# A change to a kernel

A Trainium2 kernel in Tile. Each change is traced through the code before it is run; then its result is given, and at the end why.

## The inputs

From the reference program:

~~~python
D_MODEL = 1024
BATCH = 1
SEQ = 256
DEPTH = 1
EPS = 1e-6
D_RNN = D_MODEL
RNN_BLOCKS = 8
RNN_BW = D_RNN // RNN_BLOCKS
CONV_W = 4
LRU_C = 8.0
N_HEADS = 8
HEAD_DIM = 128
D_ATT = N_HEADS * HEAD_DIM
MOBA_BLOCK = 256
MOBA_TOPK = 3
Q_CHUNK = 16
ROPE_DIMS = HEAD_DIM // 4
ROPE_THETA = 500000.0
N_BRANCH = 2
D_BRANCH = D_MODEL
D_IN = 2 * D_RNN + 3 * D_ATT + N_BRANCH * D_MODEL
N_EXPERTS = 32
TOP_K = 4
D_FF = D_MODEL
SWIGLU_LIMIT = 7.0
SWIGLU_ALPHA = 1.702
EXPERT_ROWS = 256
kernel_name = 'hybrid_rglru_moba_moe_adaln'
_drawn_inputs = setup_inputs
def setup_inputs(seed: int = 0) -> dict:
    key = jax.random.key(seed)
    ks = jax.random.split(key, 32)
    f32 = jnp.float32
    L = DEPTH
    def nrm(k, shape, scale):
        return jax.random.normal(k, shape, f32) * scale
    u = jax.random.uniform(ks[13], (L, D_RNN), f32, 0.9, 0.999)
    a0 = u ** (1.0 / LRU_C)
    return {
        'x': nrm(ks[0], (BATCH, SEQ, D_MODEL), 1.0),
        'c': nrm(ks[1], (BATCH, D_MODEL), 1.0),
        'positions': jnp.tile(jnp.arange(SEQ, dtype=jnp.int32)[None, :], (BATCH, 1)),
        'ada_w': nrm(ks[2], (L, D_MODEL, 6 * D_MODEL), 0.5 * D_MODEL ** -0.5),
        'ada_b': nrm(ks[3], (L, 6 * D_MODEL), 0.01),
        'norm1_g': 1.0 + nrm(ks[4], (L, D_MODEL), 0.02),
        'norm2_g': 1.0 + nrm(ks[5], (L, D_MODEL), 0.02),
        'w_in': nrm(ks[6], (L, D_MODEL, D_IN), D_MODEL ** -0.5),
        'conv_w': nrm(ks[7], (L, CONV_W, D_RNN), CONV_W ** -0.5),
        'conv_b': nrm(ks[8], (L, D_RNN), 0.01),
        'w_rg_a': nrm(ks[9], (L, RNN_BLOCKS, RNN_BW, RNN_BW), RNN_BW ** -0.5),
        'b_rg_a': nrm(ks[10], (L, D_RNN), 0.01),
        'w_rg_x': nrm(ks[11], (L, RNN_BLOCKS, RNN_BW, RNN_BW), RNN_BW ** -0.5),
        'b_rg_x': nrm(ks[12], (L, D_RNN), 0.01),
        'lru_lambda': jnp.log(a0) - jnp.log1p(-a0),
        'q_norm_g': 1.0 + nrm(ks[14], (L, HEAD_DIM), 0.02),
        'k_norm_g': 1.0 + nrm(ks[15], (L, HEAD_DIM), 0.02),
        'b_gate': nrm(ks[16], (L, N_BRANCH, D_MODEL), 0.01),
        'w_branch': nrm(ks[17], (L, N_BRANCH, D_BRANCH, D_MODEL), D_BRANCH ** -0.5),
        'w_out': nrm(ks[18], (L, D_MODEL, D_MODEL), D_MODEL ** -0.5),
        'w_router': nrm(ks[19], (L, D_MODEL, N_EXPERTS), D_MODEL ** -0.5),
        'b_router': nrm(ks[20], (L, N_EXPERTS), 0.01),
        'w_up': nrm(ks[21], (L, N_EXPERTS, D_MODEL, 2 * D_FF), D_MODEL ** -0.5),
        'b_up': nrm(ks[22], (L, N_EXPERTS, 2 * D_FF), 0.01),
        'w_down': nrm(ks[23], (L, N_EXPERTS, D_FF, D_MODEL), D_FF ** -0.5),
        'b_down': nrm(ks[24], (L, N_EXPERTS, D_MODEL), 0.01),
    }
def setup_inputs(seed=0):
    import zlib
    import numpy as np
    out = dict(_drawn_inputs(seed))
    spreads = {}
    factors = {'ada_b': 3.302,
     'norm1_g': 8.0,
     'norm2_g': 13.838,
     'conv_b': 5.976,
     'b_rg_a': 46.395,
     'b_rg_x': 40.402,
     'q_norm_g': 8.0,
     'k_norm_g': 8.0,
     'b_gate': 35.416,
     'b_router': 33.352,
     'b_up': 55.957,
     'b_down': 200.0}
    for name, (base, spread) in spreads.items():
        noise = np.random.default_rng([zlib.crc32(name.encode()), seed]).standard_normal(out[name].shape)
        drawn = base * np.exp(spread * noise) if base else spread * noise
        out[name] = __import__('jax').numpy.asarray(drawn.astype(out[name].dtype))
    for name, factor in factors.items():
        out[name] = (out[name] * factor).astype(out[name].dtype)
    return out
~~~

## The kernel

This version passes the check below. Parts that the changes do not touch are left out, as marked.

~~~python
from contextlib import ExitStack
import concourse.bass as bass
import concourse.tile as tile
from concourse import mybir
F32 = mybir.dt.float32
F32R = mybir.dt.float32r
BF16 = mybir.dt.bfloat16
I32 = mybir.dt.int32
AF = mybir.ActivationFunctionType
ALU = mybir.AluOpType
AX = mybir.AxisListType
ET = mybir.EngineType
PSUM = bass.MemoryType.PSUM
P = 128
D = 1024
S = 256
NT = S // P
KB = D // P
NH = 8
HD = 128
NE = 32
CAP = 64
# ... lines 23 to 25 left out
RING_A = 6
RING_C = 6
BOXES = 8
# ... lines 29 to 83 left out
class Estimate:
# ... lines 85 to 90 left out
    def add(self, name, dur):
# ... lines 92 to 97 left out
def body(ctx, tc, x, smalls, rowv, pos, ada, w_in, w_rg, w_br, w_out, w_router,
# ... lines 99 to 102 left out
    V, A = Timed(nc.vector, est, "dve"), Timed(nc.scalar, est, "act")
    G, T = Timed(nc.gpsimd, est, "pool"), Timed(nc.tensor, est, "pe")
    ctx.enter_context(tc.manual_schedule())
    const = ctx.enter_context(tc.tile_pool(name="const", bufs=1))
    ringA = ctx.enter_context(tc.tile_pool(name="ringA", bufs=1))
    def load(src, h, pool, tag="gran"):
        g = pool.tile([P, 2048], F32, tag=tag, name="gran")
        nc.sync.dma_start(g, src[:, 2048 * h:2048 * h + 2048])
        return g
    fl, fx, fps = (ExitStack() for _ in range(3))
    frX = ctx.enter_context(tc.tile_pool(name="frX", bufs=1))
# ... lines 114 to 122 left out
    nc.scalar.dma_start(rv, bass.AP(tensor=rowv.tensor, offset=rowv.offset, ap=[[0, P], [1, RVW]]))
# ... lines 124 to 129 left out
    G.iota(jp, pattern=[[1, P]], base=0, channel_multiplier=-1, allow_small_or_imprecise_dtypes=True)
    ident = const.tile([P, P], F32, name="ident")
    V.tensor_scalar(ident, jp, 0.0, None, op0=ALU.is_equal)
# ... lines 133 to 141 left out
    V.tensor_scalar(silc, silc, 0.5, None, op0=ALU.mult)
    silr = frC.tile([P, D], F32, name="silr")
    frL = fl.enter_context(tc.tile_pool(name="frL", bufs=1))
# ... lines 145 to 152 left out
    big = ctx.enter_context(tc.tile_pool(name="big", bufs=1, side="right", reuse_waits="tile"))
# ... lines 154 to 175 left out
        def grab(self, name, shape, dt=F32, pools=None):
# ... lines 177 to 211 left out
        at = max([t for t, s in S4.free if s[0] == i], default=0.0)
# ... lines 213 to 222 left out
    PM = Slots(*[(psf, f"mm_{i}") for i in range(4)])
    P1 = Slots(*[(psf, f"ps_{i}") for i in range(4)])
    T4, T1 = [P, 4, S], [P, 512]
    def acopy(o, i):
        A.activation(o, i, AF.Copy)
# ... lines 228 to 252 left out
    held, free_a = [], [f"g{i}" for i in range(RING_A)]
    for g in free_a:
        ringA.tile([P, 2048], F32, tag=g, name="gran")
# ... lines 256 to 285 left out
        if key in held:
# ... lines 287 to 326 left out
    h1h = big.tile([P, KB, S], F32R, tag="b0", name="h1h")
# ... lines 328 to 334 left out
        V.tensor_tensor(h1[k][1], hk, h1[k][0].bitcast(F32), op=ALU.subtract)
# ... lines 336 to 343 left out
        V.tensor_tensor(lo, piece, hi.bitcast(F32), op=ALU.subtract)
# ... lines 345 to 409 left out
        at, end = est.ready, 0.0
# ... lines 411 to 428 left out
        def __init__(self, key, kind, hl, ks=range(KB), end=None, need=None, pre=None, src=PM):
# ... lines 430 to 491 left out
    sel = const.tile([96, NE], BF16, name="sel")
    sel4 = frC.tile([P, NE], F32, name="sel4")
    iota = const.tile([P, CAP], F32, name="iota")
# ... lines 495 to 511 left out
        V.tensor_scalar(t2, t1, 2.0, None, op0=ALU.add)
        V.reciprocal(t2, t2)
        G.tensor_tensor(t1, t1, t2, op=ALU.mult)
        G.tensor_tensor(t2, t1, t1, op=ALU.mult)
# ... lines 516 to 519 left out
        G.tensor_tensor(sp2, sp2, t1, op=ALU.mult)
        G.tensor_scalar(sp2, sp2, 2.0, None, op0=ALU.mult)
        G.tensor_scalar(t0, t0, 0.0, None, op0=ALU.max)
        G.tensor_tensor(sp2, sp2, t0, op=ALU.add)
        G.tensor_scalar(spm4, sp2, -4.0, None, op0=ALU.mult)
        G.tensor_scalar(sp2, sp2, 2.0, None, op0=ALU.mult)
# ... lines 526 to 562 left out
        V.tensor_scalar(maskb, jp, 0.0, NEG, op0=ALU.is_gt, op1=ALU.mult)
        V.tensor_scalar(trib, jp, 0.0, None, op0=ALU.is_gt)
# ... lines 565 to 570 left out
        G.iota(iota, pattern=[[1, CAP]], base=1, channel_multiplier=0, allow_small_or_imprecise_dtypes=True)
# ... lines 572 to 574 left out
    def ada_cols(i):
        pool = i > 3
        for h in range(2):
# ... lines 578 to 582 left out
            for j in range(2):
# ... lines 584 to 591 left out
                else:
                    V.scalar_tensor_tensor(w[:, j, :], w[:, j, :], 1.0, silr, op0=ALU.mult, op1=ALU.mult,
                                           accum_out=mods[:, c + j:c + j + 1])
# ... lines 595 to 628 left out
    def rnn(g, grp):
# ... lines 630 to 647 left out
        for b in range(4):
# ... lines 649 to 651 left out
            T.matmul(pr[:, S:], wrg[g][:, 1, b, :], xc[:, b, :], start=False, stop=True, skip_group_check=True)
            yield "act"
            tha = yield from S2.take("tha", [P, S])
            A.activation(tha, pr[:, :S], AF.Tanh, scale=0.5, bias=hba[:, n:n + 1])
            yield "act"
            A.activation(thx[:, b, :], pr[:, S:], AF.Tanh, scale=0.5, bias=hbx[:, n:n + 1])
# ... lines 658 to 665 left out
        V.scalar_tensor_tensor(a_, a_, 1.0, s_, op0=ALU.add, op1=ALU.mult)
# ... lines 667 to 669 left out
        V.scalar_tensor_tensor(thx, thx, 1.0, xc, op0=ALU.add, op1=ALU.mult)
# ... lines 671 to 679 left out
    def rnn_tail(g):
        yield from wait("sqrt")
        a_, thx, s_ = hs[g]
        V.scalar_tensor_tensor(s_, a_, 1.0, s_, op0=ALU.add, op1=ALU.mult)
        V.memset(s_[:, :, 0:1], 1.0)
        yield "dve"
        V.scalar_tensor_tensor(thx, thx, 0.5, s_, op0=ALU.mult, op1=ALU.mult)
        yield "dve"
        for b in range(4):
            V.tensor_tensor_scan(s_[:, b, :], a_[:, b, :], thx[:, b, :], 0.0, op0=ALU.mult, op1=ALU.add)
# ... lines 690 to 693 left out
    def qk_norm(n, gname, dst, grp):
# ... lines 695 to 698 left out
        for t in range(NT):
            sq = frL.tile([P, 4, HD], BF16, tag="sq", name="sq", bufs=1)
            for j in range(4):
                A.activation(sq[:, j, :], pv[t][:, j, :], AF.Square, accum_out=ssq[:, t, j:j + 1])
            yield "act"
        for t in range(NT):
            rows.append((yield from S2.take("qrow", [P, 4, HD])))
# ... lines 706 to 708 left out
        for t in range(NT):
            V.tensor_tensor(rows[t], pv[t], rq[:, t, :].unsqueeze(2).to_broadcast([P, 4, HD]), op=ALU.mult)
# ... lines 711 to 715 left out
        for t in range(NT):
            ro = frL.tile([P, 2, 4, 2 * HALF], F32, tag="ro", name="ro", bufs=1)
            c2, s2 = (a[:, t] for a in turn[gname])
            G.tensor_tensor(ro[:, 0], rows[t][:, :, :2 * HALF],
                            c2.rearrange("p a b -> p (a b)").unsqueeze(1).to_broadcast([P, 4, 2 * HALF]), op=ALU.mult)
            for hf in range(2):
                G.tensor_tensor(ro[:, 1, :, hf * HALF:(hf + 1) * HALF], rows[t][:, :, (1 - hf) * HALF:(2 - hf) * HALF],
                                s2[:, hf, :].unsqueeze(1).to_broadcast([P, 4, HALF]), op=ALU.mult)
            G.tensor_tensor(rows[t][:, :, :2 * HALF], ro[:, 0], ro[:, 1], op=ALU.add)
            yield "pool"
        dst[n] = yield from S4.take("qk", T4, pools=QKV1 if n else QKV)
        for t in range(NT):
            tp = yield from P1.take("tp", T1)
            for j in range(4):
                T.transpose(tp[:, j * P:(j + 1) * P], rows[t][:, j, :], ident)
# ... lines 731 to 742 left out
    def attend(hp):
# ... lines 744 to 747 left out
        for t in range(NT):
            L = (t + 1) * P
            ps = yield from P1.take("sc", T1)
            for i in range(2):
                h = 2 * (hp % 2) + i
                T.matmul(ps[:, i * S:i * S + L], qT[n][:, h, t * P:(t + 1) * P], kT[n][:, h, :L],
                         start=i == 0, stop=False, skip_group_check=True)
                T.matmul(ps[:, i * S + t * P:i * S + L], identb, maskb, start=False, stop=True, skip_group_check=True)
            yield "dve"
            pr = yield from S2.take("prob", [P, 2, S])
            prs.append(pr)
# ... lines 759 to 763 left out
            for i in range(2):
                A.activation(pr[:, i, :L], sv[:, i, :], AF.Exp, bias=mx[:, i:i + 1], accum_out=sm_[:, i:i + 1])
# ... lines 766 to 773 left out
        for i in range(2):
            h = 2 * (hp % 2) + i
            tp = yield from P1.take("tp", T1)
            T.transpose(tp[:, :P], prs[0][:, i, :P], ident)
            T.transpose(tp[:, P:2 * P], prs[1][:, i, :P], ident)
            T.transpose(tp[:, 2 * P:3 * P], prs[1][:, i, P:], ident)
# ... lines 780 to 789 left out
            while ya[n] is None:
                yield "W"
            c = slice(h * P, (h + 1) * P)
            po = yield from P1.take("po", T1)
            T.matmul(po[:, :S], v_sb[n][:, 0, c], pT[:, :S], start=True, stop=False, skip_group_check=True)
            T.matmul(po[:, P:S], v_sb[n][:, 1, c], pT[:, S:], start=False, stop=True, skip_group_check=True)
# ... lines 796 to 798 left out
            copy(hi, po[:, :S])
            yield "dve"
            V.tensor_tensor(lo, po[:, :S], hi.bitcast(F32), op=ALU.subtract)
            P1.give(po)
# ... lines 803 to 808 left out
    def gelu_mul(g, grp):
# ... lines 810 to 812 left out
        tt = yield from S4.take("tt", T4, pools=(6, 7, frL, frX))
        A.activation(tt, gr_, AF.Square)
        yield "dve"
        A.activation(tt, tt, AF.Copy, scale=0.044715, bias=1.0)
        yield "dve"
        V.tensor_tensor(tt, tt, gr_, op=ALU.mult)
        yield "act"
        A.activation(tt, tt, AF.Tanh, scale=0.7978845608028654)
        yield "dve"
        V.scalar_tensor_tensor(tt, tt, 1.0, gr_, op0=ALU.add, op1=ALU.mult)
# ... lines 823 to 825 left out
        V.scalar_tensor_tensor(tt, tt, 0.5, hrnn[g], op0=ALU.mult, op1=ALU.mult)
# ... lines 827 to 830 left out
        acopy(hi, tt)
        yield "dve"
        V.tensor_tensor(lo, tt, hi.bitcast(F32), op=ALU.subtract)
        S4.give(tt)
# ... lines 835 to 837 left out
    g2b = const.tile([P, 2, 512], F32, name="g2b")
    bup = const.tile([96, 2 * D], BF16, name="bup")
    bdn = const.tile([96, D], BF16, name="bdn")
    S2_SPARE = 6
    def bias3(dst, src, n, *after):
        yield from wait(*after)
        c = n // NE
        while len(S2.free) < S2_SPARE:
            yield "W"
        b0_ = S2.grab("b0", T1)
        b0, bps = b0_[:n], [S2.grab("bp", T1, BF16) for _ in range(3)]
        G.dma_start(b0, src.rearrange("e (c j) -> (e c) j", j=512))
        yield 9.0
        for i in range(3):
            bp = bps[i][:n]
            V.tensor_copy(bp, b0)
            yield "dve"
            if i < 2:
                V.tensor_tensor(b0, b0, bp, op=ALU.subtract)
# ... lines 857 to 862 left out
    wr = frC.tile([P, KB, NE], F32, name="wr")
    crow = frC.tile([P, NE], F32, name="crow")
    def router_prep():
# ... lines 866 to 869 left out
        cb = [S2.grab("cb", [P, 4, P]) for _ in range(2)]
        for k in range(KB):
            G.tensor_copy(cb[k // 4][:, k % 4, :], shift(1, k).to_broadcast([P, P]))
        yield 9.0
        pc = yield from P1.take("rg", T1)
        for k in range(KB):
            T.matmul(pc[:, :NE], cb[k // 4][:, k % 4, :], wr[:, k, :], start=k == 0, stop=k == KB - 1)
        S2.give(*cb)
        yield "dve"
        V.tensor_tensor(crow, pc[:, :NE], rv[:, RV["brouter"][0]:RV["brouter"][1]], op=ALU.add)
        P1.give(pc)
        G.tensor_tensor(wr, wr, A2.unsqueeze(2).to_broadcast([P, KB, NE]), op=ALU.mult)
    def gates(br, g, grp):
        th = yield from S4.take("gate", T4, pools=GATE)
# ... lines 884 to 891 left out
    def zmul(br, g, grp):
        yield from wait(("th", br, g))
        th, m0 = ths[br, g], ths[0, g]
        for h in range(2):
            c = slice(2 * h, 2 * h + 2)
            pz = grp.ps[h].rearrange("p (b s) -> p b s", s=S)
            V.scalar_tensor_tensor(th[:, c], th[:, c], 1.0, pz, op0=ALU.add, op1=ALU.mult)
# ... lines 899 to 902 left out
            V.tensor_tensor(m0[:, c], m0[:, c], th[:, c], op=ALU.add)
            yield "act"
            if not h:
                yield from wait(("done", "b", 1))
                t = big.tile([P, 8, S], F32R, tag=f"b{2 + g}", name="halves")
# ... lines 908 to 911 left out
            V.scalar_tensor_tensor(ml[:, c], m0[:, c], 0.5, mh[:, c].bitcast(F32), op0=ALU.mult, op1=ALU.subtract)
# ... lines 913 to 918 left out
    def scale_out(n):
        yield from wait(("g1b", n))
        for k in range(KB):
# ... lines 922 to 943 left out
    X0 = Group(("i", 0), "t", h1, end=lambda grp: rnn(0, grp), need=lambda k: [("h1", k)], src=P1)
    X1 = Group(("i", 1), "t", h1, end=lambda grp: rnn(1, grp), need=lambda k: [("h1", k)], src=P1)
# ... lines 946 to 952 left out
    place = {c: n for n, c in enumerate(load_order)}
    def first_steps():
        nxt, t, steps = {g: 0 for g in SIDE}, 0.0, []
        while any(k < KB for k in nxt.values()):
# ... lines 957 to 959 left out
            g = min((g for g in nxt if nxt[g] < KB), key=lambda g: (at(g), SIDE.index(g)))
            t = at(g) + 1.35
            steps.append((start[g], nxt[g]))
# ... lines 963 to 966 left out
    first = first_steps()
    order = qk[0][2:] + gr_g + qk[1]
    for br in range(2):
        for g in range(2):
            order.append(Group(("i", 10 + 2 * br + g), "t", h1, end=lambda grp, br=br, g=g: gates(br, g, grp)))
        for g in range(2):
            order.append(Group(("b", 2 * br + g), "t", yparts(ya if br else yr), end=z_end(br, g),
                               need=(lambda k: [("ya", k)]) if br else (lambda k: [("yr", k // 4)])))
    order.sort(key=lambda g: later.index(g.key))
    BA = "i10 i11".split()
    est.ready = 0.0
    for i in range(4):
        spawn(ada_cols(i), i - 4)
    for i in range(4, 12):
        spawn(ada_cols(i), 1)
    spawn(prep(), 9)
    for n in range(2):
        if str(n) in SO:
            spawn(scale_out(n), 2)
    spawn(router_prep(), 20)
    for dst, src, n, after in ((bup, b_up, P, BA[0]), (bdn, b_down, 64, BA[1])):
        spawn(bias3(dst, src, n, ("done", after[0], int(after[1:]))), 20)
    for g in range(2):
        spawn(rnn_tail(g), 12 + g)
    spawn(sqrt_both(), 12)
# ... lines 992 to 1002 stand in the diff
        yv = Y[:, t, 512 * n:512 * n + 512]
        if str(n) not in SO:
            V.tensor_tensor(ps[t], ps[t], g1b[:, n, :], op=ALU.mult)
        V.tensor_tensor(yv, yv, ps[t], op=ALU.add)
    x2, r2b = [], const.tile([P, 3, NT], BF16, name="r2b")
    def move(eng, o, i):
        acopy(o, i) if eng is A else eng.tensor_copy(o, i)
    def x2_hi(t, h, xd, eng):
        c = slice(512 * h, 512 * h + 512)
        xd.append(S2.grab("xd", T1))
        move(eng, x2[0][:, t, c], Y[:, t, c])
    def x2_sub(t, h, xd, eng):
        c = slice(512 * h, 512 * h + 512)
        eng.tensor_tensor(xd[0], Y[:, t, c], x2[0][:, t, c], op=ALU.subtract)
    def x2_mid(t, h, xd, eng):
        move(eng, x2[1][:, t, 512 * h:512 * h + 512], xd[0])
    def x2_lo(t, h, xd, eng):
        c = slice(512 * h, 512 * h + 512)
        eng.tensor_tensor(x2[2][:, t, c], xd[0], x2[1][:, t, c], op=ALU.subtract)
        S2.give(xd[0])
    def wo_end(grp):
        yield from wait(("g1b", 0), ("g1b", 1))
        for t in range(NT):
            resid(0, t, grp.ps)
            grp.src.give(grp.ps[t])
            ready["r0", t] = est.ready
            yield "dve"
    nxt_src = [(w_up[e, j] if j < 4 else w_down[e, j - 4]) for e in range(NE) for j in range(6)]
    final, PIECES = [], [slice(*map(int, v.split("-"))) for v in "0-256 256-512".split()]
    slots, eg, free_box = [], [], [6, 1, 2, 3, 0, 7, 5, 4]
    turns = BOXES + RING_A + RING_C
    def load_to(n):
        for i in range(len(eg), min(n, 2 * len(nxt_src))):
            if i < 2 * len(nxt_src) - 2:
                eg.append(load(nxt_src[i // 2], i % 2, *slots[i % turns]))
            else:
                pool, tag = (*slots[i % turns], "gran")[:2]
                eg.append(pool.tile([P, 2048], F32, tag=tag, name="gran"))
            dma[0] = max(dma[0], clock["pe"] + 1.5) + 2.92
        if len(eg) == 2 * len(nxt_src) and not final:
            final.append(True)
            src = nxt_src[-1].rearrange("p (h i q d) -> p h i q d", h=2, i=2, q=2)
            for c in PIECES:
                for h in range(2):
                    nc.sync.dma_start(eg[h - 2].rearrange("p (i q d) -> p i q d", i=2, q=2)[:, :, :, c], src[:, h, :, :, c])
    FREE_AT = {0: [("done", *g.key) for g in order if g.hl is h1], 2: [("done", "o", 1)], 4: [("done", "b", 2), ("done", "b", 3)],
# ... lines 1049 to 1052 left out
    def advance():
        for i in list(free_box):
            if (not seq or dma[0] < clock["pe"] + LEAD) and box_free(i) and S4.drop(i):
                free_box.remove(i)
                slots.append((big, f"b{i}"))
                load_to(len(slots))
        while free_a and in_ring[0] > ring_size() and (not seq or dma[0] < clock["pe"] + LEAD):
            in_ring[0] -= 1
            slots.append((ringA, free_a.pop(0)))
            load_to(len(slots))
    in_ring = [RING_A]
    wo = [Group(("o", n), "r", lambda k: tuple(m[:, k % 4, :] for m in mix[k // 4]), end=wo_end if n == 0 else None,
                need=lambda k: [("mix", k // 4, k % 4 // 2)],
                pre=lambda k, n=n: [("so", n, k)] if str(n) in SO else [], src=P1 if n else PM) for n in range(2)]
    wo[1].late.append(None)
# ... lines 1068 to 1071 left out
    nmx = col(NT, "nmx", const)
    m8 = frC.tile([P, NT, 8], F32, name="m8")
    m8x = frC.tile([P, NT, 8], F32, name="m8x")
    mr = frC.tile([P, NT, NE], F32, name="mr")
    lgT = S2.grab("lgT", [P, NT, P])
    G.memset(m8x, 3e38)
    assert S4.drop(frX)
    x2.extend(frX.tile([P, NT, D], BF16, tag=f"x4_{i}", name="x2", bufs=1) for i in range(3))
    x1T = [S4.grab("x1T", T4, pools=(frL,)) for n in range(2)]
    pl = [P1.grab("pl", T1) for t in range(NT)]
    def turn_rows(n, t, tp):
        tp.append(PM.grab("tp", T1))
        yv = Y[:, t, 512 * n:512 * n + 512]
        for j in range(4):
            T.transpose(tp[0][:, j * P:(j + 1) * P], yv[:, j * P:(j + 1) * P], ident)
# ... lines 1087 to 1089 left out
    def squares(n, t, eng):
        sq = S2.grab("sq2", T1)
        yv = Y[:, t, 512 * n:512 * n + 512]
        if eng is A:
            A.activation(sq, yv, AF.Square, accum_out=ssn[:, t, n:n + 1])
        else:
            eng.scalar_tensor_tensor(sq, yv, 1.0, yv, op0=ALU.mult, op1=ALU.mult, accum_out=ssn[:, t, n:n + 1])
        S2.give(sq)
    def logits(n, t):
        for q in range(4):
            T.matmul(pl[t][32 * q:32 * q + 32, :P], wr[:, 4 * n + q, :], x1T[n][:, q, t * P:(t + 1) * P],
# ... lines 1101 to 1103 left out
    def turn_logits(t):
        T.matmul(pl[t][:, P:P + NE], lgT[:, t, :], sel4, start=True, stop=True, skip_group_check=True)
    def mean_rows(t):
        r = r2[:, t:t + 1]
        V.tensor_tensor(r, ssn[:, t, 0:1], ssn[:, t, 1:2], op=ALU.add)
        V.tensor_scalar(r, r, 1.0 / D, EPS, op0=ALU.mult, op1=ALU.add)
# ... lines 1110 to 1112 left out
    def pick(i, t):
        if i == 0:
            V.scalar_tensor_tensor(lg[:, t, :], pl[t][:, P:P + NE], r2[:, t:t + 1], crow, op0=ALU.mult, op1=ALU.add)
# ... lines 1116 to 1121 left out
        else:
            V.tensor_tensor(Mb[:, t, :], mr[:, t], lg[:, t, :], op=ALU.not_equal)
    pp = PM.grab("pp", T1)[:, :3 * NE].rearrange("p (a b) -> p a b", b=NE)
    oh0 = const.tile([P, NT, CAP], BF16, name="oh0")
    def resid1(t):
        resid(1, t, wo[1].ps)
        wo[1].src.give(wo[1].ps[t])
    def places(t):
        for r in range(t, 3):
            T.matmul(pp[:, r, :], trib if r == t else onesb, Mb[:, t, :], start=t == r == 0, stop=t == 1 and r == 2,
                     skip_group_check=True)
    r2d = col(NT, "r2d")
    def split_scales():
        G.tensor_copy(r2b[:, 0, :], r2)
        G.tensor_tensor(r2d, r2, r2b[:, 0, :], op=ALU.subtract)
        G.tensor_copy(r2b[:, 1, :], r2d)
        G.tensor_tensor(r2b[:, 2, :], r2d, r2b[:, 1, :], op=ALU.subtract)
    def first_places():
        V.scalar_tensor_tensor(posn, pp[:, :NT, :], 1.0, Mb, op0=ALU.add, op1=ALU.mult)
        for t in range(NT):
            V.tensor_scalar(oh0[:, t, :], iota, posn[:, t, 0:1], None, op0=ALU.is_equal)
    tasks = {}
    LOW = [(("pool", 1.1),), (("pool", 1.1),)]
    def task(key, deps, fn, *engs):
        tasks[key] = deps, fn, engs
    for i, args in enumerate(wo[1].late[1:]):
        task(("o", i), [("o", i - 1)] * (i > 0), lambda _, args=args: rstep(*args), ("pe", 0.64))
    for t in range(NT):
        task(("r", 1, t), [("o", 3)] * t, lambda _, t=t: resid1(t), ("dve", 0.73 if "1" in SO else 1.33))
        for n in range(2):
            tp, xd, r = [], [], [("r", n, t)]
            task(("T", n, t), r, lambda _, tp=tp, n=n, t=t: turn_rows(n, t, tp), ("pe", 0.43))
            task(("X", n, t), [("T", n, t)], lambda e, tp=tp, n=n, t=t: take_rows(n, t, tp, e), ("act", 0.48), ("dve", 0.6))
            task(("L", n, t), [("X", n, t)] + [("L", 0, t)] * n, lambda _, n=n, t=t: logits(n, t), ("pe", 0.29))
            task(("sq", n, t), r, lambda e, n=n, t=t: squares(n, t, e), ("act", 0.61), ("dve", 0.65))
            task(("hi", n, t), r, lambda e, xd=xd, n=n, t=t: x2_hi(t, n, xd, e), ("act", 0.52), ("dve", 0.33))
            task(("sub", n, t), [("hi", n, t)], lambda e, xd=xd, n=n, t=t: x2_sub(t, n, xd, e), ("dve", 0.6), *LOW[n])
            task(("mid", n, t), [("sub", n, t)], lambda e, xd=xd, n=n, t=t: x2_mid(t, n, xd, e), ("act", 0.52), ("dve", 0.33))
            task(("lo", n, t), [("mid", n, t)], lambda e, xd=xd, n=n, t=t: x2_lo(t, n, xd, e), ("dve", 0.6), *LOW[n])
        task(("ms", t), [("sq", 0, t), ("sq", 1, t)], lambda _, t=t: mean_rows(t), ("dve", 0.27))
        task(("rs", t), [("ms", t)], lambda _, t=t: scale_rows(t), ("pool", 0.47))
        task(("lc", t), [("L", 1, t)], lambda e, t=t: copy_logits(t, e), ("act", 0.16), ("dve", 0.2))
        task(("lt", t), [("lc", t)], lambda _, t=t: turn_logits(t), ("pe", 0.15))
        for i, dur in enumerate((0.16, 0.10, 0.07, 0.11, 0.10)):
# ... lines 1166 to 1172 stand in the diff
    for key in reversed(list(tasks)):
        tail[key] = min(d for _, d in tasks[key][2]) + 0.13 + max([tail[k] for k in tail if key in tasks[k][0]], default=0.0)
    LAZY = 0.4
    ends = {("r", 0, t): ready["r0", t] for t in range(NT)}
    at = dict(clock)
    objs = {"dve": V, "act": A, "pool": G, "pe": T}
    while len(ends) < len(tasks) + NT:
        best = None
        for key, (deps, fn, engs) in tasks.items():
            if key in ends or any(d not in ends for d in deps):
                continue
            when = max([0.0] + [ends[d] + 0.13 for d in deps])
            end, start, eng = min((max(at[e], when) + d, max(at[e], when), e) for e, d in engs)
            if best is None or start - LAZY * tail[key] < best[0]:
                best = start - LAZY * tail[key], key, eng, end
# ... lines 1188 to 1194 stand in the diff
    fl.close()
    fx.close()
    ringC = ctx.enter_context(tc.tile_pool(name="ringC", bufs=1, side="right", reuse_waits="tile"))
    assert len(eg) == BOXES + RING_A
    for i in reversed(range(RING_C)):
        slots.insert(BOXES + RING_A, (ringC, f"c{i}"))
        ringC.tile([P, 2048], F32, tag=f"c{i}", name="gran")
# ... lines 1202 to 1219 stand in the diff
        oh = al(wk, [P, NT, P], BF16, "oh")[:, :, :n]
        for t in range(NT):
            for i, (e, off) in enumerate(pairs):
# ... lines 1223 to 1230 stand in the diff
            for t in range(NT):
                T.matmul(pr, r2b[:, i, t:t + 1].to_broadcast([P, P]), oh[:, t, :], start=i == 0 and t == 0,
# ... lines 1233 to 1239 stand in the diff
                k = 4 * hh + j
                for i in range(3):
                    for t in range(NT):
                        T.matmul(pg[:, j, :n], x2[i][:, t, k * P:(k + 1) * P], oh[:, t, :],
                                 start=j == 0 and i == 0 and t == 0, stop=i == 2 and t == NT - 1, skip_group_check=True)
            V.tensor_tensor(pg[:, :, :n], pg[:, :, :n], rs.unsqueeze(1).to_broadcast([P, 4, n]), op=ALU.mult)
            for j in range(4):
                k = 4 * hh + j
                if j % 2:
                    V.tensor_scalar(xT[:, k, :], pg[:, j, :n], A2[:, k:k + 1], shift(1, k), op0=ALU.mult, op1=ALU.add)
                else:
                    A.activation(xT[:, k, :], pg[:, j, :n], AF.Identity, scale=A2[:, k:k + 1], bias=shift(1, k))
        return xT
    def swiglu(ac, gl, n):
        gm = al(wk, [P, 256], F32, "gm")[:, :n]
        V.tensor_scalar(gm, gl[:, :n], 7.0, None, op0=ALU.min)
        V.tensor_scalar(ac, gl[:, n:2 * n], 7.0, -7.0, op0=ALU.min, op1=ALU.max)
# ... lines 1257 to 1266 stand in the diff
                return src[:, base + q * 512:base + (q + 1) * 512]
            v = src[:, base + (q // 2) * 512:base + (q // 2 + 1) * 512].rearrange("p (a c) -> p a c", a=2)
            return v[:, :, (q % 2) * P:(q % 2 + 1) * P]
        def outp(q):
            o = pu[w * q:w * q + w, :nn]
            return o if ng == 2 else o.rearrange("p (a c) -> p a c", a=2)
        for q in range(ng):
            T.matmul(outp(q), selb, cols(bup, p * D, q), start=True, stop=False, skip_group_check=True,
                     tile_position=(0, w * q))
        for k in range(KB):
            if k == 5 and early is not None:
                early()
            for q in range(ng):
                T.matmul(outp(q), xT[:, k, c0:c0 + w], cols(wu[4 * p + k // 2], (k % 2) * D, q),
                         start=False, stop=k == KB - 1, skip_group_check=True, tile_position=(0, w * q))
# ... lines 1282 to 1295 stand in the diff
            for i, f in enumerate((e, e + 1, e)):
# ... lines 1297 to 1307 stand in the diff
    def act_T(ac, w):
        ng = P // w
        pt_ = bank("tt")
        nj = 2 if ng == 2 else 1
        for j in range(nj):
            T.transpose(pt_[:, j * P:(j + 1) * P], ac[:, j * P:(j + 1) * P], ident)
        aT = al(wk, [P, 4, CAP], F32, "aT", 2)
        if ng == 2:
            acopy(aT.rearrange("p (h j) s -> p h j s", h=2), pt_[:, :256].rearrange("p (j h s) -> p h j s", j=2, h=2))
        else:
            acopy(aT[:, :, :w], pt_[:, :P].rearrange("p (q s) -> p q s", q=4))
        return aT
    def down_parts(pds, w, odd):
        n = D * w // P
        return [(pds[q] if w == CAP else pds[0], (q + odd) % (P // w) * w, slice(q * n, q * n + n)) for q in range(P // w)]
    def down(pds, aT, wdp, w, p, odd=0, ks=range(4), cs=slice(0, 512)):
        for i in ks:
            for pd, r, c in down_parts(pds, w, odd):
                n = min(D * w // P, cs.stop) - cs.start
                T.matmul(pd[r:r + w, cs.start:cs.start + n], aT[:, i, :w],
# ... lines 1328 to 1334 stand in the diff
    def scatter(og, i, ds, c):
        for t in range(NT):
            sc = bank(f"sc{t}")[:, :c.stop - c.start]
            T.matmul(sc, og[:, 2 * i + t, :], ds, start=True, stop=True)
            yv = Y[:, t, c]
            V.tensor_tensor(yv, yv, sc, op=ALU.add)
    def scaled(pds, q):
# ... lines 1342 to 1383 stand in the diff
    pend, pds = None, None
    def finish(q):
        scatter(pend[0], q, pend[2], slice(512 * q, 512 * q + 512))
    for e in range(NE):
        odd, last = e % 2, e == NE - 1
        c0 = 0 if odd or e == 0 else CAP
        b0 = 12 * e
        wu, wd = eg[b0:b0 + 8], (eg[b0 + 8:b0 + 10], eg[b0 + 10:b0 + 12])
        acs, aTs = [], []
        for p in range(2):
            acs.append(al(wk, [P, 256], F32, "ac", 2))
            up(e, xT, c0, wu, CAP, p, acs[p], finish if pend else None,
               (lambda: aTs.append(act_T(acs[0], CAP))) if p else None)
            if pend and p == 0:
# ... lines 1398 to 1407 stand in the diff
            window = slots_of_pair(e - 1)
        if last:
            break
        down(pds, aTs[0], wd[0], CAP, 0, odd)
        aT1 = act_T(acs[1], CAP)
        if not odd:
            xT = gather(*onehot([(e + 1, 0), (e + 2, 0)] if e + 2 < NE else [(e + 1, 0)], CAP))
# ... lines 1415 to 1421 stand in the diff
    down(pds, aTs[0], wd[0], CAP, 0, odd, range(2, 4))
    ds = al(wk, [P, KB, P], F32, "xT").rearrange("p (q a) s -> p q (a s)", q=2)
    def finish_cols(c):
        for t in range(NT):
            sc = bank(f"sc{t}").rearrange("p (q a) -> p q a", q=2)[:, :, :c.stop - c.start]
            for q in range(2):
                T.matmul(sc[:, q], og[:, 2 * q + t, :], ds[:, q, c], start=q == 0, stop=q == 1, skip_group_check=True)
            yv = Y[:, t, :].rearrange("p (q a) -> p q a", q=2)[:, :, c]
            V.tensor_tensor(yv, yv, sc, op=ALU.add)
            nc.sync.dma_start(out[t * P:(t + 1) * P, :].rearrange("p (q a) -> p q a", q=2)[:, :, c], yv)
    for n, c in enumerate(PIECES):
        down(pds, aT1, wd[1], CAP, 1, odd, cs=c)
        for q in range(2):
            V.tensor_tensor(ds[:, q, c], pds[q][:, c], g2b[:, q, c], op=ALU.mult)
        if n:
            finish_cols(PIECES[n - 1])
    finish_cols(PIECES[-1])
def layout(i):
    import numpy as np
    def a(n):
        return np.ascontiguousarray(i[n])
    def colv(v):
        return v.reshape(-1, P).T
    ab = a("ada_b")[0].reshape(6, D)
    abp = ab.reshape(6, KB, P)
    abp = np.concatenate([np.stack([abp[[0, 1]], abp[[3, 4]]]).transpose(0, 2, 1, 3).reshape(-1), abp[[2, 5]].reshape(-1)])
# ... lines 1448 to 1457 left out
    w_in = a("w_in")[0].reshape(KB, P, 14, 512).transpose(2, 1, 0, 3).reshape(14, P, 4096)
    w_in = w_in[[0, 1, 4, 5, 6, 7, 8, 9, 2, 3, 10, 11, 12, 13]]
    w_rg = np.stack([a("w_rg_a")[0], a("w_rg_x")[0]]).reshape(2, 2, 4, P, P).transpose(1, 3, 0, 2, 4)
    w_br = a("w_branch")[0].reshape(2, KB, P, 2, 512).transpose(0, 3, 2, 1, 4).reshape(4, P, 4096)
    w_out = a("w_out")[0].reshape(KB, P, 2, 512).transpose(2, 1, 0, 3).reshape(2, P, 4096)
    w_router = a("w_router")[0].reshape(KB, P, NE).transpose(1, 0, 2)
    wu = a("w_up")[0].reshape(NE, 2, 4, P, 2, 2, 2, 256)
    wu = wu.transpose(0, 5, 1, 3, 2, 6, 4, 7).reshape(NE, 4, P, 4096)
    bu = a("b_up")[0].reshape(NE, 2, 2, 2, 256).transpose(0, 2, 3, 1, 4).reshape(NE, 2 * D)
    wd = a("w_down")[0].reshape(NE, 2, 4, P, D).transpose(0, 1, 3, 2, 4).reshape(NE, 2, P, 4096)
    return {
        "x": a("x")[0], "smalls": sm, "rowv": rowv, "pos": a("positions")[0].reshape(NT, P).T, "ada": ada,
        "w_in": w_in, "w_rg": w_rg, "w_br": w_br, "w_out": w_out, "w_router": w_router,
        "w_up": wu, "b_up": bu, "w_down": wd, "b_down": a("b_down")[0],
    }
def kernel(**inputs):
# ... lines 1474 to 1478 left out
    for name, v in layout(inputs).items():
        v = np.ascontiguousarray(v)
        arrays[f"in_{name}"] = v
        args[name] = nc.dram_tensor(f"in_{name}", v.shape, mybir.dt.from_np(v.dtype), kind="ExternalInput").ap()
    args["out"] = nc.dram_tensor("out", (S, D), F32, kind="ExternalOutput").ap()
# ... lines 1484 to 1486 left out
    return r.results[0]["out"].reshape(1, S, D)
~~~

## The check

Each version is built for the chip and then run in the instruction-level simulator with its race detector on. The run must end, and the outputs must be finite and agree with the reference within bounds. A version can fail by a data race, a semaphore race, a deadlock, NaN or inf, wrong values, a read of memory that it has not written, or a refusal by the build. The simulator fills memory that was never written with NaN and refuses most reads of bytes that still belong to an earlier tile. Tile gives a tile its slot at its first write; tiles of one tag take their slots in the order in which the code first writes them, while other ready work may be reordered; a deadlock over slots is found when the kernel is built. The race detector takes semaphore waits and drains, with what follows from them, as order. Queue order serves between TensorE's matmuls and transposes, except in the row-tile case below; on another engine it does not order a compute instruction's write after an earlier compute instruction's read, whatever the distance. It also counts as data races, when nothing orders them, two engines on one PSUM bank and 32-partition quadrant, reads included; two matmuls from different row tiles of one tiling mode into one bank and quadrant; and two Pool instructions in which different Q7 cores both read or both write the same 16 partitions, the cores being counted from each operand's start partition. A wait on an engine's compute instruction covers its earlier compute instructions. Most reads of SBUF or PSUM bytes last written under another tensor's name are refused, padding included.

## Change 1, to the kernel above

~~~diff
--- before.py
+++ after.py
@@ -992,11 +992,10 @@
     Y = x_sb
     ssn = frC.tile([P, NT, 2], F32, name="ssn")
     gate = const.tile([P, NT, NE], F32, name="gate")
-    Mk = const.tile([P, NT, NE], F32, name="Mk")
     Mb = const.tile([P, NT, NE], BF16, name="Mb")
     posn = const.tile([P, NT, NE], F32, name="posn")
     gsum = col(NT, "gsum", const)
-    cnt = const.tile([1, NE], I32, name="cnt")
+    cnt = const.tile([P, NE], F32, name="cnt")
     r2 = col(NT, "r2", const)
     lg = frC.tile([P, NT, NE], F32, name="lg")
     def resid(n, t, ps):
@@ -1166,7 +1165,7 @@
             task(("pick", i, t), [("pick", i - 1, t)] if i else [("lt", t), ("rs", t)], lambda _, i=i, t=t: pick(i, t), ("dve", dur))
         task(("pp", t), [("pick", 4, t)] + [("pp", 0)] * t, lambda _, t=t: places(t), ("pe", 0.08))
     task("r2b", [("rs", 0), ("rs", 1)], lambda _: split_scales(), ("pool", 0.8))
-    task("cnt", [("pp", 1)], lambda _: acopy(cnt, pp[0:1, 2, :]), ("act", 0.1))
+    task("cnt", [("pp", 1)], lambda _: acopy(cnt, pp[:, 2, :]), ("act", 0.1))
     task("posn", [("pp", 1)], lambda _: first_places(), ("dve", 0.6))
     task("end", ["posn", "cnt", "r2b"] + [("lo", n, t) for n in range(2) for t in range(NT)], lambda _: None, ("pe", 1.0))
     tail = {}
@@ -1188,7 +1187,6 @@
         _, key, eng, end = best
         at[eng] = ends[key] = end
         tasks[key][1](objs[eng])
-    V.tensor_copy(Mk, Mb)
     V.tensor_scalar(nmx, m8[:, :, 0], -1.0, None, op0=ALU.mult)
     G.tensor_copy(gate, lg)
     fps.close()
@@ -1202,18 +1200,10 @@
     wk = ctx.enter_context(tc.tile_pool(name="wk", bufs=1, reuse_waits="tile"))
     pse = ctx.enter_context(tc.tile_pool(name="pse", bufs=1, space=PSUM))
     load_to(turns)
-    SUB = 32
-    cache = [None]
-    def al(pool, shape, dt, tag, bufs=1, key=None):
-        if cache[0] is None:
-            return pool.tile(shape, dt, tag=tag, name=tag, bufs=bufs)
-        key = key or tag
-        if key not in cache[0]:
-            cache[0][key] = pool.tile(shape, dt, tag=tag, name=tag, bufs=bufs)
-        return cache[0][key]
+    MORE_AT = 16
+    def al(pool, shape, dt, tag, bufs=1):
+        return pool.tile(shape, dt, tag=tag, name=tag, bufs=bufs)
     def bank(key):
-        if cache[0] is not None:
-            key = {"tt": "ga1", "dn": "ga0", "up1": "ga1", "sc0": "up0", "sc1": "ga1"}.get(key, key)
         return al(pse, [P, 512], F32, *{"tt": ("tt", 2), "sc0": ("ga0",), "sc1": ("ga1",)}.get(key, (key,)))
     def onehot(pairs, w):
         n = w * len(pairs)
@@ -1223,8 +1213,6 @@
                 V.tensor_scalar(oh[:, t, i * w:(i + 1) * w], iota[:, :w], float(off), posn[:, t, e:e + 1],
                                 op0=ALU.add, op1=ALU.is_equal)
         return oh, n
-    def spare(a, b):
-        return al(wk, [P, 512], F32, "ds")[:, :a * b].rearrange("p (a b) -> p a b", a=a)
     def gather(oh, n):
         pr = bank("tt")[:, :n]
         for i in range(3):
@@ -1233,7 +1221,7 @@
                          stop=i == 2 and t == NT - 1)
         rs = al(wk, [P, 256], F32, "gm")[:, :n]
         acopy(rs, pr)
-        xT = al(wk, [P, KB, P], F32, "xT")[:, :, :n] if n > SUB else spare(KB, n)
+        xT = al(wk, [P, KB, P], F32, "xT")[:, :, :n]
         for hh in range(2):
             pg = bank(f"ga{hh}").rearrange("p (a b) -> p a b", b=P)
             for j in range(4):
@@ -1257,10 +1245,12 @@
         A.activation(gl[:, :n], gm, AF.Sigmoid, scale=1.702)
         V.scalar_tensor_tensor(ac, ac, 1.0, gm, op0=ALU.add, op1=ALU.mult)
         V.tensor_tensor(ac, ac, gl[:, :n], op=ALU.mult)
+    def bias_row(e):
+        return sel[:, e:e + 1] if isinstance(e, int) else e
     def up(e, xT, c0, wu, w, p, ac, mid=None, early=None):
         ng = P // w
         nn = D // ng
-        selb = sel[:, e:e + 1].to_broadcast([96, w])
+        selb = bias_row(e).to_broadcast([96, w])
         pu = bank(f"up{p}")
         def cols(src, base, q):
             if ng == 2:
@@ -1282,14 +1272,6 @@
         if mid is not None:
             mid(p)
         swiglu(ac, pu, nn // 2)
-    def slots_of(e, off):
-        pg = al(wk, [P, NT, 224], F32, "pg")
-        G.memset(pg, 0.0)
-        for t in range(NT):
-            o = pg[:, t, P - SUB:P]
-            V.tensor_scalar(o, iota[:, :SUB], float(off), posn[:, t, e:e + 1], op0=ALU.add, op1=ALU.is_equal)
-            V.tensor_scalar(o, o, gate[:, t, e:e + 1], None, op0=ALU.mult)
-        return lambda q, t: pg[:, t, P - SUB - SUB * q:2 * P - SUB - SUB * q]
     def slots_of_pair(e):
         pg = al(wk, [P, NT, 224], F32, "pg")
         for t in range(NT):
@@ -1297,11 +1279,11 @@
                 V.tensor_scalar(pg[:, t, CAP * i:CAP * i + CAP], iota, posn[:, t, f:f + 1], gate[:, t, f:f + 1],
                                 op0=ALU.is_equal, op1=ALU.mult)
         return lambda q, t: pg[:, t, CAP * q:CAP * q + P]
-    def scat_mats(window, h=0):
+    def scat_mats(window):
         po = bank("tt").rearrange("p (a b) -> p a b", b=P)
         for i in range(2):
             for t in range(NT):
-                T.transpose(po[:, 2 * i + t, :], window(2 * h + i, t), ident)
+                T.transpose(po[:, 2 * i + t, :], window(i, t), ident)
         og = al(wk, [P, 4, P], F32, "og")
         acopy(og, po)
         return og
@@ -1328,7 +1310,7 @@
                          wdp[i // 2][:, i % 2 * D + c.start + cs.start:i % 2 * D + c.start + cs.start + n],
                          start=False, stop=p == 1 and i == 3, skip_group_check=True, tile_position=(0, r))
     def down_bias(e, pds, w, odd=0):
-        selb = sel[:, e:e + 1].to_broadcast([96, w])
+        selb = bias_row(e).to_broadcast([96, w])
         for pd, r, c in down_parts(pds, w, odd):
             T.matmul(pd[r:r + w, :D * w // P], selb, bdn[:, c], start=True, stop=False, skip_group_check=True,
                      tile_position=(0, r))
@@ -1342,42 +1324,93 @@
         ds = al(wk, [P, 512], F32, "ds")
         V.tensor_tensor(ds, pds[q], g2b[:, q, :], op=ALU.mult)
         return ds
-    engs = [ET.PE, ET.DVE, ET.Activation, ET.Pool]
-    def beyond(e, c, wu, wd):
-        x_ = gather(*onehot([(e, CAP + SUB * c)], SUB))
+    LISTED, MAX_MORE = 3 * NE, (4 * S - 1) // CAP
+    turn_no = wk.tile([P, LISTED], BF16, name="turn_no")
+    more_of = wk.tile([1, 16], I32, name="more_of")
+    n_more = wk.tile([1, 1], I32, name="n_more")
+    def list_more():
+        li = al(wk, [P, 4, P], F32, "og")[:, :, :LISTED]
+        one, tmp, turns_, flags = (li[:, i, :] for i in range(4))
+        other = al(wk, [P, 2, P], F32, "pg")[:, :, :LISTED]
+        of_expert, skipped = (other[:, i, :] for i in range(2))
+        G.memset(one, 1.0)
+        G.iota(of_expert, pattern=[[0, 3], [1, NE]], base=0, channel_multiplier=0, allow_small_or_imprecise_dtypes=True)
+        G.iota(skipped, pattern=[[CAP, 3], [0, NE]], base=CAP, channel_multiplier=0, allow_small_or_imprecise_dtypes=True)
+        for m in range(3):
+            c = slice(m * NE, (m + 1) * NE)
+            V.tensor_tensor(flags[:, c], cnt, skipped[:, c], op=ALU.is_gt)
+        V.tensor_tensor_scan(turns_, one, flags, 0.0, op0=ALU.mult, op1=ALU.add)
+        V.tensor_copy(n_more, turns_[0:1, LISTED - 1:LISTED])
+        V.tensor_tensor(turn_no, turns_, flags, op=ALU.mult)
+        ids = al(wk, [P, 16], F32, "ids")
+        V.memset(ids[0:1, :], 0.0)
+        for j in range(MAX_MORE):
+            V.scalar_tensor_tensor(tmp[0:1, :], turn_no[0:1, :], float(j + 1), of_expert[0:1, :], op0=ALU.is_equal,
+                                   op1=ALU.mult, accum_out=ids[0:1, j:j + 1])
+        V.tensor_copy(more_of, ids[0:1, :])
+    def place_more(j):
+        li = al(wk, [P, 4, P], F32, "og")[:, :, :LISTED]
+        mine, tmp, skipped = (li[:, i, :] for i in range(3))
+        G.iota(skipped, pattern=[[CAP, 3], [0, NE]], base=CAP, channel_multiplier=0, allow_small_or_imprecise_dtypes=True)
+        cols = al(wk, [P, 16], F32, "ids")
+        V.tensor_scalar(mine, turn_no, float(j + 1), None, op0=ALU.is_equal)
+        V.scalar_tensor_tensor(tmp, mine, 1.0, skipped, op0=ALU.mult, op1=ALU.mult, accum_out=cols[:, 0:1])
+        for m in (1, 2):
+            V.tensor_tensor(mine[:, :NE], mine[:, :NE], mine[:, m * NE:(m + 1) * NE], op=ALU.add)
+        for t in range(NT):
+            V.scalar_tensor_tensor(tmp[:, :NE], mine[:, :NE], 1.0, posn[:, t, :], op0=ALU.mult, op1=ALU.mult,
+                                   accum_out=cols[:, 2 + t:3 + t])
+            V.tensor_scalar(cols[:, 2 + t:3 + t], cols[:, 2 + t:3 + t], cols[:, 0:1], None, op0=ALU.subtract)
+            V.scalar_tensor_tensor(tmp[:, :NE], mine[:, :NE], 1.0, gate[:, t, :], op0=ALU.mult, op1=ALU.mult,
+                                   accum_out=cols[:, 4 + t:5 + t])
+        V.scalar_tensor_tensor(tmp[:96, :NE], mine[:96, :NE], 1.0, sel, op0=ALU.mult, op1=ALU.mult,
+                               accum_out=cols[:96, 6:7])
+        row = al(wk, [96, 1], BF16, "row")
+        V.tensor_copy(row, cols[:96, 6:7])
+        return cols, row
+    def one_more(j):
+        e = nc.values_load(more_of[0:1, j:j + 1], engines=[ET.SP], min_val=0, max_val=NE - 1)
+        w = [load(src[bass.ds(e, 1), i].rearrange("a p c -> (a p) c"), h, *slots[(len(eg) + 2 * n + h) % turns])
+             for n, (src, i) in enumerate([(w_up, i) for i in range(4)] + [(w_down, i) for i in range(2)]) for h in range(2)]
+        cols, row = place_more(j)
+        oh = al(wk, [P, NT, P], BF16, "oh")[:, :, :CAP]
+        for t in range(NT):
+            V.tensor_scalar(oh[:, t, :], iota, cols[:, 2 + t:3 + t], None, op0=ALU.is_equal)
+        x_ = gather(oh, CAP)
         og = al(wk, [P, 4, P], F32, "og")
-        acs = [og[:, p, :] for p in range(2)]
+        acs = [og[:, 2 * p:2 * p + 2, :].rearrange("p a b -> p (a b)") for p in range(2)]
         for p in range(2):
-            up(e, x_, 0, wu, SUB, p, acs[p])
-        window = slots_of(e, CAP + SUB * c)
-        pd = bank("dn")
-        down_bias(e, [pd], SUB)
+            up(row, x_, 0, w[:8], CAP, p, acs[p])
+        pds = [al(pse, [P, 512], F32, f"dn{q}") for q in range(2)]
+        down_bias(row, pds, CAP)
         for p in range(2):
-            down([pd], act_T(acs[p], SUB), wd[p], SUB, p)
-        ds = al(wk, [P, 512], F32, "ds")[:, :256]
-        for q in range(4):
-            r = slice(SUB * q, SUB * q + SUB)
-            V.tensor_tensor(ds[r], pd[r, :256], g2b[r, q // 2, q % 2 * 256:q % 2 * 256 + 256], op=ALU.mult)
-        for h in range(2):
-            og = scat_mats(window, h)
-            for i in range(2):
-                q = 2 * h + i
-                scatter(og, i, ds, slice(256 * q, 256 * q + 256))
-    def over(e, wu, wd):
-        cv = nc.values_load(cnt[0:1, e:e + 1], engines=engs, min_val=0, max_val=S)
-        def level(c):
-            with tc.If(cv > CAP + SUB * c):
-                beyond(e, c, wu, wd)
-                if CAP + SUB * (c + 1) < S:
-                    level(c + 1)
-        cache[0] = {}
+            down(pds, act_T(acs[p], CAP), (w[8:10], w[10:12])[p], CAP, p)
+        pg = al(wk, [P, NT, 224], F32, "pg")
+        V.memset(pg, 0.0)
+        for t in range(NT):
+            for i in (0, 2):
+                V.tensor_scalar(pg[:, t, CAP * i:CAP * i + CAP], iota, cols[:, 2 + t:3 + t], cols[:, 4 + t:5 + t],
+                                op0=ALU.is_equal, op1=ALU.mult)
+        og = scat_mats(lambda q, t: pg[:, t, CAP * q:CAP * q + P])
+        for q in range(2):
+            r, rest = slice(CAP * q, CAP * q + CAP), slice(CAP - CAP * q, P - CAP * q)
+            ds = al(wk, [P, 512], F32, "ds")
+            V.tensor_tensor(ds[r], pds[q][r], g2b[r, q, :], op=ALU.mult)
+            V.memset(ds[rest], 0.0)
+            scatter(og, q, ds, slice(512 * q, 512 * q + 512))
+    def all_more():
+        n = nc.values_load(n_more[0:1, 0:1], engines=[ET.PE, ET.DVE, ET.Activation, ET.Pool, ET.SP], min_val=0,
+                           max_val=MAX_MORE)
+        def level(j):
+            with tc.If(n > j):
+                one_more(j)
+                if j + 1 < MAX_MORE:
+                    level(j + 1)
         level(0)
-        cache[0] = None
-    over(0, eg[:8], (eg[8:10], eg[10:12]))
     xT = gather(oh0, CAP)
     for t in range(NT):
         A.activation(gate[:, t, :], gate[:, t, :], AF.Exp, bias=nmx[:, t:t + 1])
-    G.tensor_tensor(gate, gate, Mk, op=ALU.mult)
+    G.tensor_tensor(gate, gate, Mb, op=ALU.mult)
     V.tensor_reduce(gsum, gate, axis=AX.X, op=ALU.add)
     V.reciprocal(gsum, gsum)
     G.tensor_tensor(gate, gate, gsum.unsqueeze(2).to_broadcast([P, NT, NE]), op=ALU.mult)
@@ -1398,10 +1431,14 @@
                 pend[2] = scaled(pds, 1)
             if e == 0:
                 load_to(4 * p + 4 + turns)
+        if e == 0:
+            list_more()
+        if e == MORE_AT:
+            assert len(eg) == b0 + turns - 4
+            all_more()
         if not odd:
             pds = [al(pse, [P, 512], F32, f"dn{q}") for q in range(2)]
         if e:
-            over(e, wu, wd)
             load_to(b0 + 8 + turns)
         down_bias(e, pds, CAP, odd)
         if odd:
@@ -1415,7 +1452,7 @@
         else:
             og = scat_mats(window)
         down(pds, aT1, wd[1], CAP, 1, odd)
-        load_to(b0 + 12 + turns)
+        load_to(b0 + 12 + turns - (4 if e + 1 == MORE_AT else 0))
         pend = [og, pds, scaled(pds, 0)] if odd else None
     down(pds, aTs[0], wd[0], CAP, 0, odd, range(2))
     aT1, og = act_T(acs[1], CAP), scat_mats(window)
~~~

### Trace

1. Hunks in order.
 - `Mk` is removed. `cnt` becomes F32 [128,32], and its task copies `pp[:, 2, :]` on ACT.
 - The `cache` logic, `slots_of`, `spare`, `SUB` and the level-wise `over` are removed. `bias_row` is added, and `scat_mats` loses `h`.
 - `list_more`, `place_more`, `one_more` and `all_more` are added. They use tags `og`, `pg`, `ids`, `oh`, `xT`, `gm`, `aT`, `ds`, `row` and banks tt, ga0/1, up0/1, dn0/1.
 - `gate` is multiplied by `Mb` on Pool.
 - The listing runs at e=0 and the extra work once at e=16. `load_to` is held back by 4 at e=15.

2. `cnt`. `places(t)` runs matmuls into `pp[:, r, :]`; r=2 gets `onesb` from both token tiles, stopping at t=1. `pp[:, :NT, :]` is read on all partitions by `first_places`, and the same output shape serves r=2, so all 128 rows of `cnt` hold the total. `("cnt", [("pp", 1)])` still orders it. ACT reading PSUM is legal.

3. `Mk` gone: is a mixed F32×BF16 Pool product legal? `x2_sub` can run on Pool with a BF16 second input, so the dtype mix is already in use. `Mb` is a const tile written by the picks. Closed.

4. `list_more` values. `LISTED`=96, `MAX_MORE`=1023//64=15. `skipped` is 64, 128, 192 for m=0..2; flag = cnt > that. cnt=256 gives 3 flags, cnt=65 gives 1, cnt=64 none. The scan computes 1·state+flag, the running count. `turn_no` is count·flag, at most 15, exact in BF16. The sum of (cnt-1)//64 over 1024 picks is at most 15, so the bound holds. For j=0..14 the accum output picks the expert id; column 15 comes from `V.memset(ids[0:1, :], 0.0)`. `more_of` copies 16 written columns. `one`, `of_expert`, `skipped`, `flags` and `turns_` are written over the width read; `tmp` is only written.

5. Tags at e=0: `og` is 4·128 F32, `pg` here 256 elements against 448 in `slots_of_pair`. Neither holds a live tile at e=0: `window` and `og` first come at odd e. The reads end before e=1.

6. `place_more(j)`. `mine` is one-hot in 96; `cols[:,0]`=64(m+1). Adding the m=1,2 blocks leaves a one-hot over experts. `cols[:,2+t]`=posn−off. For posn=70, off=64, this is 6, matching iota (base 1) at slot 5; the removed code compared iota+off with posn, the same. Unchosen posn=0 gives a negative value and no match. Columns 2..5 are written on all rows, column 6 on 96 rows and read on 96. `row` equals the sum of mine·sel, that is `sel[:, e]`, as `bias_row` needs.

7. Does `one_more` overwrite weights still needed? At e=15, b0=180: `load_to(b0+8+turns)`=208, then 180+12+20−4=208, a no-op. At e=16, b0=192, and the assert wants 192+20−4=208. It holds. Loads use slots (208..219)%20=8..19. Slots 8..19 held eg[188..199]: 15's `wd`, read at e=15, and 16's `wu`, read by the two `up` calls just before. eg[200..203] (16's `wd`) sit in 0..3 and eg[204..207] in 4..7, untouched. Afterwards `load_to(220)` takes eg 208..219 into slots 8..19. A second extra turn reuses slots 8..19 only after its predecessor's `up` and `down` in code order.

8. Live tiles at e=16. `finish(0)` and `finish(1)` run as `mid` in both `up` calls, and `scaled(pds, 1)` runs at p=0, so `pend`'s `og`, `ds`, dn0 and dn1 are done. `xT` of e=14 covers experts 15 and 16 and had its last read in `up` p=1. New `pds` for e=16 are taken after `all_more`. Still live: `acs[1]` in `ac`, which `one_more` avoids by placing its acs in `og`; and `aTs[0]`.

9. `aT` has two slots, one held by `aTs[0]`. `one_more` makes two `aT` tiles in sequence. Could the second demand the held slot and deadlock? `down(pds, act_T(acs[p], CAP), ...)` finishes the first tile's reads before the second `act_T` first writes. Slots come from a free pool, so the second can take the first's slot. Strict rotation would deadlock; nothing printed shows that.

10. PSUM: tt×2, ga0, ga1, up0, up1, dn0, dn1 make 8 banks, no new one. `sc0`/`sc1` map to ga0/ga1, whose gather readers come earlier. The Trainium skill says that one matmul starting a group clears the written bits over its whole bank × quadrants; here dn0 gets rows 0–63 and dn1 rows 64–127, each started by `down_bias` in its own bank.

11. Layout of the scatter. `pg` is memset, then filled at columns 0–63 and 128–191. Window 0 is columns 0–127, window 1 is 64–191: slots at rows 0–63 and 64–127 after the transposes. `down_parts` with odd=0 puts half q at rows 64q. `ds[r]` is written there, `rest` is zeroed (64–127 for q=0, 0–63 for q=1), so the 128-row contraction reads only written, finite values. The operands of `ds[r]` start at the same partition.

12. `acs[p]` is `og[:, 2p:2p+2]`, 256 columns, the width `swiglu` writes with nn=512. Its last read, `act_T`, precedes the `og` of `scat_mats`. `li` ends inside `place_more`. `pg` and `oh` are sequential.

13. Conditionals. `n` is loaded on PE, DVE, ACT, Pool and SP, so the engine issuing the DMAs also branches. `e` is loaded on SP only, where `nc.sync.dma_start` uses it. `src[bass.ds(e,1), i]` gives [1,128,4096], rearranged to [128,4096] and halved; range 0..31 is in bounds. Fifteen nested Ifs now hold DMAs; register pressure and untaken-branch accounting belong to the builder, and the printed lines show no breach.

14. Space: wk gains 192+64+4+64+2=326 bytes per partition before padding, const loses 256. A small growth; the total cannot be formed.

15. Gates: `one_more` at e=16 reads `gate` after Exp, mask and normalisation. Scatters add into Y on DVE in order with the others.

16. No fault follows from the printed lines. The riskiest new access is the twelve conditional loads into ring slots; `assert len(eg) == b0 + turns - 4` and the slot arithmetic of step 7 close it. The residual risk is slot handling for `aT` and DMAs inside nested Ifs. The forecast is a pass.

Verdict before the run: it passes the check (chance of passing: 77 in 100).

### Result

The version deadlocked.

~~~text
DeadlockException: Deadlock detected!
Tile aT_6498 (needed by I-6316, BassTileConditionalBlock from kernel.py::1405) is waiting for a slot of tag 'aT' (without tag= or offset=, a tile's tag is its name) of pool 'wk' (bufs=2); only 1 of that tag's slots is held (by aT_6282), but this control-flow block can't start until as many are free as its body uses.
If the tiles on a line above must be live at the same time, raise bufs= for their tag or give some of them another tag.
  line 1521, in kernel: with tile.TileContext(nc) as tc, ExitStack() as ctx:
~~~

## Trying a fix

The message says that the conditional block needs tile aT_6498 and cannot start until as many slots of tag `aT` are free as its body uses, while aT_6282 holds one of the two. In `one_more`, two `act_T` calls make the body use both slots. At e=16 the `early` lambda in `up` p=1 makes `aTs[0]`, which the first `down` reads only after `all_more()`. So the block waits for a release that comes behind it. The call of `all_more()` at this place set it off; step 9 reasoned tile by tile, not by the block. A repair has to keep `aT` empty across the block. Making `aTs[0]` after it costs no space, and `acs[0]` may wait in `ac`, a tag that the body never uses.

~~~diff
--- before.py
+++ after.py
@@ -1427,5 +1427,5 @@
             acs.append(al(wk, [P, 256], F32, "ac", 2))
             up(e, xT, c0, wu, CAP, p, acs[p], finish if pend else None,
-               (lambda: aTs.append(act_T(acs[0], CAP))) if p else None)
+               (lambda: aTs.append(act_T(acs[0], CAP))) if p and e != MORE_AT else None)
             if pend and p == 0:
                 pend[2] = scaled(pds, 1)
@@ -1437,4 +1437,5 @@
             assert len(eg) == b0 + turns - 4
             all_more()
+            aTs.append(act_T(acs[0], CAP))
         if not odd:
             pds = [al(pse, [P, 512], F32, f"dn{q}") for q in range(2)]
~~~

Both `aT` slots are free when the block is reached, since expert 15's were read by its `down` calls, and each nested level starts after its predecessor's reads. The two `ac` tiles stay live across the block, within their bufs=2. No space is added. Of the body's other tags, `og`, `pg`, `ds`, `xT`, `gm`, the banks and ring slots 8 to 19 have had their last reads. The remaining risk is a fault in the conditional body that the deadlock hid. Chance of passing: 80 in 100.

The patched version passed the check.

The run confirms that holding no `aT` tile across the block lets the build finish and the check pass; the patched version was not run on a chip. For the check it cures the fault, and the order of the code at the other experts is unchanged. At e=16 it gives up the `early` transpose inside `up`. "A repair has to keep `aT` empty" is too strong: a body needing one slot would fit beside the held tile.

## Why change 1 failed

The deciding rule comes from the message: where, as here, the tile that holds a slot of a tag is not used in the block's body, as many slots of that tag as the body uses must be free before the block starts, whatever reuse its own order would allow. In the starting kernel `aTs[0]` was also live when the Ifs were entered, from expert 1 on. There `over` set `cache[0] = {}` before `level(0)`, and `al` then made one tile per key for the whole nest, so one free `aT` slot was enough.

On a chip. The build stops while the instructions are being ordered, so no program exists and nothing reaches a chip.

The trace in hindsight. Step 9 had the right tag and the right holder, asked whether the second tile could deadlock, and closed with "the second can take the first's slot". That assumed slots inside an If are taken and given back one by one before the block's need is counted, as in straight code.

Step 1 listed the removal of the `cache` logic, but no later step asked what it had done. The old `over` set `cache[0] = {}` just before `level(0)` and `None` just after. That wrapper around exactly the conditional code showed its purpose before the run.

Step 8 listed `aTs[0]` as live, which was half of the count. Step 13 weighed registers and branches but not slots. Step 16 concluded that no fault follows and forecast a pass, which was false. It named the ring loads as the riskiest access, though it kept `aT` as a residual risk. In the patched version those loads stand as the change wrote them, and it passes. The arithmetic of step 7 holds on recount.

To carry over. When a change puts tile allocations inside a `tc.If`, or removes a cache that shared tiles there, count per tag the slots the whole body uses. Compare that with `bufs` minus the slots held across the block by tiles that the body does not use. Count no more slots than `bufs`, however many the allocations: the fifteen levels of the patched body make thirty `aT` tiles in turn, and they pass with two slots, both free at the start. But do not take the need for one slot merely because the tiles are live one after another. Where the count is short, end the held tile's life before the block, make it after, or let the body share one tile, as the old cache did.
